# A change to a kernel

A Trainium2 kernel in raw Bass. Each change is traced through the code before it is run; then its result is given, and at the end why.

## The inputs

From the reference program:

~~~python
D_MODEL = 2048
BATCH = 1
SEQ = 128
DEPTH = 1
DEC_BATCH = 1
DEC_SEQ = 256
PAST_LEN = 128
GRID_W = 64
D_MIX = D_MODEL
GLA_WIDTH = D_MIX // 2
GLA_HEADS = 4
GLA_DV = GLA_WIDTH // GLA_HEADS
GLA_DK = GLA_DV // 2
GLA_KDIM = GLA_HEADS * GLA_DK
GLA_RANK = 16
GLA_TAU = 16.0
GLA_CHUNK = 64
HY_WIDTH = D_MIX - GLA_WIDTH
HY_ORDER = 2
HY_SHORT = 3
HY_BANDS = 16
HY_PE_DIM = 1 + 2 * HY_BANDS
HY_FILTER_HIDDEN = 64
HY_TARGET = 1e-2
HY_FAST_PCT = 0.3
HY_SLOW_PCT = 1.5
N_GROUPS = 4
EXP_PER_GROUP = 4
N_EXPERTS = N_GROUPS * EXP_PER_GROUP
TOP_K_IN_GROUP = 2
D_EXPERT = D_MODEL // 4
N_IN_COLS = 2 * GLA_KDIM + 2 * GLA_WIDTH + 2 * GLA_RANK + (HY_ORDER + 1) * HY_WIDTH
EPS = 1e-6
kernel_name = 'hybrid_gla_hyena_hmoe_diffusion_step'
~~~

The reference program's inputs, by name, type and shape:

~~~text
x_prompt: float32 [1, 128, 2048]
x_sample: float32 [1, 256, 2048]
c: float32 [1, 2048]
state_gla_fwd: float32 [1, 1, 4, 128, 256]
state_gla_bwd: float32 [1, 1, 4, 128, 256]
c_ctx: float32 [2048]
w_ada: float32 [1, 2048, 12288]
b_ada: float32 [1, 12288]
g_pre_mix: float32 [1, 2048]
g_post_mix: float32 [1, 2048]
g_pre_ffn: float32 [1, 2048]
g_post_ffn: float32 [1, 2048]
w_in: float32 [1, 2048, 6176]
w_dec_f: float32 [1, 16, 512]
b_dec_f: float32 [1, 512]
w_dec_b: float32 [1, 16, 512]
b_dec_b: float32 [1, 512]
g_gla: float32 [1, 256]
hy_conv_w: float32 [1, 3, 3072]
hy_conv_b: float32 [1, 3072]
hy_w1: float32 [1, 33, 64]
hy_b1: float32 [1, 64]
hy_w2: float32 [1, 64, 64]
hy_b2: float32 [1, 64]
hy_w3: float32 [1, 64, 4096]
hy_freq: float32 [1, 64]
hy_bias: float32 [1, 2, 1024]
g_hy: float32 [1, 1024]
w_out: float32 [1, 2048, 2048]
w_router_grp: float32 [1, 2048, 4]
b_router_grp: float32 [1, 4]
w_router_exp: float32 [1, 2048, 16]
b_router_exp: float32 [1, 16]
w_exp_gate: float32 [1, 16, 2048, 512]
w_exp_up: float32 [1, 16, 2048, 512]
w_exp_down: float32 [1, 16, 512, 2048]
~~~

## The kernel

This version passes the check below. Parts that the changes do not touch are left out, as marked.

~~~python
import math
from contextlib import ExitStack
import numpy as np
import concourse.bass as bass
from concourse import mybir
F32 = mybir.dt.float32
I32 = mybir.dt.int32
ALU = mybir.AluOpType
ACT = mybir.ActivationFunctionType
AX = mybir.AxisListType
P = 128
D = 2048
KT = D // P
SEQ, DEC = 128, 256
NT = (SEQ + DEC) // P
TOK = NT * P
COND = [0, 1, 1]
HEADS, DK, DV, CHUNK = 4, 128, 256, 64
NCH = TOK // CHUNK
# ... lines 20 to 25 left out
NG, EPG = 4, 4
NE = NG * EPG
# ... lines 28 to 34 left out
BLK = 64
MAXB = NE + (2 * TOK - 2) // BLK
# ... lines 37 to 46 left out
def shape_constants():
    ident = np.eye(P, dtype=np.float32)
# ... lines 49 to 85 left out
class Engine:
    def __init__(self, eng, step_sem):
        self.e, self.step, self.n, self.last = eng, step_sem, {}, None
    def op(self, ins, sem=None):
        sem = self.step if sem is None else sem
        ins.then_inc(sem, 1)
        self.n[sem.name] = self.n.get(sem.name, 0) + 1
        self.last = (sem, self.n[sem.name])
    def sync(self):
        self.e.wait_ge(*self.last)
# ... lines 96 to 100 left out
AT_GAIN = AT_MOD + 6 * NCOL
MEM = AT_GAIN + 4 * NCOL
MOE_SLOTS = [0, SLOT, 2 * SLOT, 20480, 30720, 12288, 16384, 34816, 38912]
LOADS_A_EXPERT = 6
def build(nc, T):
    ctx = ExitStack()
    with ctx:
# ... lines 108 to 110 left out
        def S(name):
            if name not in sems:
                sems[name] = ctx.enter_context(nc.semaphore(name))
            return sems[name]
# ... lines 115 to 122 left out
        ones = sb("ones", [P, P])
# ... lines 124 to 131 left out
        wpair = sb("wpair", [P, 2, NT])
        tab_i = sb("tab_i", [P, NE + 1], I32)
# ... lines 134 to 136 left out
        ident, tri = base[:, 0:P], base[:, P:2 * P]
# ... lines 138 to 140 left out
        pos_row = base[:, at_row:at_row + BLK]
# ... lines 142 to 146 left out
        ps = ctx.enter_context(nc.psum_tensor("ps", [P, 8, NCOL], F32))
# ... lines 148 to 206 left out
        r_log, r_ex, r_grp = small(NT, NG + NE), small(2, NT, 4), small(NT, 4)
        r_t4, r_pri, r_oh = small(NT, 4), small(NT, 4), small(2, NT, 4)
        r_top, r_t1, r_pg, r_m2 = small(NT), small(NT), small(NT), small(NT)
        r_one, r_pair, r_slot = small(2, NT, NE), small(NT, NE), small(NT, NE)
        r_nb, r_end, r_first, r_cmp = small(NE), small(NE), small(NE), small(NE, TOK // BLK)
        r_sl, r_n, r_pos = small(2 * NT), small(2 * NT), small(2 * NT)
        r_step, r_blk, r_tok = small(2 * NT, MAXB + 2), small(2 * NT, MAXB + 1), small(2 * NT, BLK)
        r_sel = at(rt_at[0], NT, EPG * NG)
        small(NT * EPG * NG)
        r_here = small(NT, BLK)
        r_share, r_row = small(2 * NT), small(2 * NT)
        r_last = at(AT_GAIN, 2 * NT, BLK)
        scat = attm.rearrange("p a b c -> p (a b c)")[:, 0:NT * P].rearrange("p (t n) -> p t n", t=NT)
# ... lines 220 to 241 left out
        uses, used = {}, {b: [] for b in range(8)}
# ... lines 243 to 245 left out
        def wait_read(eng, reader, key):
            eng.wait_ge(S(f"free_{reader}{uses[key][0]}"), nth_read(reader, key))
        def take(pe, bank, key, readers=("dve",)):
            assert key not in uses, key
            if used[bank]:
                for r in uses[used[bank][-1]][1]:
                    wait_read(pe, r, used[bank][-1])
            uses[key] = (bank, readers, len(used[bank]) + 1)
            used[bank].append(key)
        def filled(key):
            return S(f"full{uses[key][0]}")
        def read(eng, key):
            bank, _, nth = uses[key]
            eng.wait_ge(S(f"full{bank}"), nth)
            return bank
        def freed(reader, key):
            return S(f"free_{reader}{uses[key][0]}")
# ... lines 263 to 272 left out
        def slot_done(ins, key=None):
# ... lines 274 to 277 left out
            else:
                ins.then_inc(filled(key), 1)
# ... lines 280 to 317 left out
        def _(pe):
            mm, tr = nc.tensor.matmul, nc.tensor.transpose
# ... lines 320 to 322 left out
            tr(ps[:, 5, 0:50], rowsA, ident[0:50, 0:50]).then_inc(filled("colA"), 1)
            pe.wait_ge(S("in_rowsB"), 32)
            take(pe, 4, "colB")
            tr(ps[:, 4, 0:96], rowsB, ident[0:96, 0:96]).then_inc(filled("colB"), 1)
            pe.wait_ge(S("in_mlp"), 16 * 9)
            take(pe, 3, "hid1")
            mm(ps[0:HID, 3, 0:TOK], w1s, pe_sb, start=True, stop=True).then_inc(filled("hid1"), 1)
            def ada_sum(m):
# ... lines 331 to 334 left out
                for c in range(2):
                    for j in range(2):
                        r = 32 * (2 * a + j)
                        mi = mm(ps[r:r + 32, bank, b * 256:(b + 1) * 256], one_col[:, c, :],
                                chunk_sums(m)[:, c, j * 256:(j + 1) * 256], start=(c == 0), stop=(c == 1),
                                skip_group_check=True)
                mi.then_inc(filled(key), 1)
            ada_at = [0]
            def ada_step():
# ... lines 344 to 346 left out
                for n in range(8):
# ... lines 348 to 353 left out
                    if k == KT - 1 and n == 3:
                        m.then_inc(filled(key), 1)
                slot_done(m, key if k == KT - 1 else None)
            def x_turn(kt):
# ... lines 358 to 360 left out
                m.then_inc(filled(f"xT{kt}"), 1)
            pe.wait_ge(S("sT_ready"), 2)
            for k in range(KT):
                ada_step()
                if k == KT - 8:
                    pe.wait_ge(S("hid_ready"), 1)
                    take(pe, 3, "hid2")
                    mm(ps[:, 3, 0:TOK], w2s, ftmp[0:HID, 1, :], start=True, stop=True).then_inc(filled("hid2"), 1)
# ... lines 369 to 372 left out
            def mod_columns(q, bank):
# ... lines 374 to 376 left out
                m.then_inc(filled(f"modT{q}"), 1)
# ... lines 378 to 381 left out
            def project_half(key, kind, w, col0, kh, readers=("act",), between=None, banks=(0, 1, 2, 3),
# ... lines 383 to 385 left out
                for m_ in range(n):
# ... lines 387 to 391 left out
                    for k in range(8):
# ... lines 393 to 401 left out
                        if k == 7 and (m_ < n - 1 or kh == 0):
                            if kh == 1:
                                m.then_inc(filled(bk), 1)
# ... lines 405 to 419 left out
            for k in range(KT):
                j = k % 4
                m = mm(ps[32 * j:32 * j + 32, 4, 0:TOK], wlr[:, k, :], hT[:, k, :], start=(k < 4), stop=(k >= KT - 4),
                       skip_group_check=True)
            m.then_inc(filled("lr"), 1)
            wait_read(pe, "act", "lr")
            pe.wait_ge(S("in_dec"), 128)
            for d in range(2):
                for h in range(HEADS):
                    take(pe, 4 + h % 2, f"la{d}{h}", ("act", "dve"))
                    mm(ps[:, 4 + h % 2, 0:TOK], wdec[:, d, h * DK:(h + 1) * DK], lrT,
                       start=True, stop=True).then_inc(filled(f"la{d}{h}"), 1)
# ... lines 432 to 434 left out
            for d in range(2):
                pe.wait_ge(S("ks_ready"), d + 1)
                for t in range(NT):
# ... lines 438 to 440 left out
                    m.then_inc(filled(f"ks{d}{t}"), 1)
            project("g0", "tm", w_in, COL_G)
            def gla_updates(h):
                wait_read(pe, "act", "ks12")
                wait_read(pe, "act", "v1_2")
                for i in range(5):
                    for d in range(2):
# ... lines 448 to 452 left out
                        m.then_inc(filled(f"upd{h}{i}{d}"), 1)
                    if i < 4:
                        yield
            def gla_scores(h, t):
# ... lines 457 to 460 left out
                m.then_inc(filled(f"att{h}{t}"), 1)
            def gla_output(h, t):
# ... lines 463 to 472 left out
                for d, c in inter:
                    r = CHUNK * (c % 2)
                    m = mm(ps[r:r + CHUNK, o, 0:DV], Pb[d][:, h, c * CHUNK:(c + 1) * CHUNK],
                           Sst[:, d, STATE_IN[d][c], :], start=False, stop=(d, c) == inter[-1],
                           skip_group_check=True)
                m.then_inc(filled(f"o{h}{t}"), 1)
# ... lines 479 to 487 left out
            def hy_turn(hb, part, banks=(2, 3, 2), chunk=None):
                for t in range(NT):
                    if t == 0:
                        wait_read(pe, "dve", f"hy{hb}{part}_3")
# ... lines 492 to 496 left out
                    m.then_inc(filled(key), 1)
# ... lines 498 to 500 left out
            def transform(src, table, key, bank, readers):
                take(pe, bank, key, readers)
                mm(ps[:, bank, :], dft[:, table, :], src, start=True, stop=True).then_inc(filled(key), 1)
            def filter_taps(ho):
# ... lines 505 to 507 left out
                for t in range(NT):
                    for d in range(2):
                        half, key = slice(HID * d, HID * (d + 1)), f"f{ho}{t}{d}"
                        take(pe, (7, 4, 5, 6, 7, 4)[2 * t + d], key)
                        mm(ps[:, uses[key][0], :], hdn[half, t * P:(t + 1) * P], w3[half, :], start=True,
                           stop=True).then_inc(filled(key), 1)
            def filter_norms(ho):
                pe.wait_ge(S("absf_ready"), NT * (ho + 1))
                for s, tiles in enumerate(TILES):
                    take(pe, 5 + s, f"norm{ho}{s}")
                    for t in tiles:
                        m = mm(ps[:, 5 + s, :], ones[:, :], fs[:, t, :], start=(t == tiles[0]), stop=(t == tiles[-1]))
                    m.then_inc(filled(f"norm{ho}{s}"), 1)
# ... lines 521 to 536 left out
            def conv_back(ho):
                for t in range(NT):
                    pe.wait_ge(S("Y_ready"), 6 * ho + 2 * t + 2)
                    take(pe, 4 + t, f"c{ho}{t}")
                    for i in range(2):
                        m = mm(ps[:, 4 + t, :], dft[:, BACK + 2 * t + i, :], Yb[:, 2 * t + i, :], start=(i == 0),
                               stop=(i == 1))
                    m.then_inc(filled(f"c{ho}{t}"), 1)
            project_half("g1", "tm", w_in, COL_G + NCOL, 0)
            project_half("g1", "tm", w_in, COL_G + NCOL, 1, head=gla_head(0))
            for hb, part, ho in HYENA_BLOCKS:
                where = (f"hy{hb}{part}", "fm", w_in, COL_HY + part * HYW + hb * HALF)
                both = ("act", "dve")
                if (hb, part) == (0, 0):
# ... lines 551 to 553 left out
                if (hb, part) == (0, 1):
# ... lines 555 to 568 left out
                for _ in hy_turn(hb, part):
                    pass
                conv_ahead(ho)
            def turn_y(g, banks):
                pe.wait_ge(*((S("ygla_ready"), NT * HEADS), (S("yhy_ready"), NT))[g])
                for kt in range(8):
                    bank = banks[kt % 2]
                    take(pe, bank, f"yT{g}{kt}", ("act",))
                    for t in range(NT):
# ... lines 578 to 580 left out
                        m = tr(ps[:, bank, toks], src, ident)
                    m.then_inc(filled(f"yT{g}{kt}"), 1)
# ... lines 583 to 599 left out
            def turn_h2(t):
                pe.wait_ge(S("x2_scaled"), t + 1)
                for g in range(4):
# ... lines 603 to 605 left out
                    take(pe, bank, key, ("act" if g % 2 == 0 else "dve",))
                    for i in range(4):
                        kt = 4 * g + i
                        m = tr(ps[:, bank, i * P:(i + 1) * P], h_tm[:, t, kt * P:(kt + 1) * P], ident)
                    m.then_inc(filled(key), 1)
            def route(t):
                wait_read(pe, "act", f"h2T{t}2")
                wait_read(pe, "dve", f"h2T{t}3")
                if t == 0:
                    pe.wait_ge(S("in_router"), 64)
                    take(pe, 5, "routerT", ("act",))
                toks = slice(t * P, (t + 1) * P)
                for k in range(KT):
                    j = k % 4
                    m = mm(ps[32 * j:32 * j + 32, 5, toks], wr[:, k, :], hT[:, k, toks], start=(k < 4),
                           stop=(k >= KT - 4), skip_group_check=True)
                if t == NT - 1:
                    m.then_inc(filled("routerT"), 1)
            last_w = [None, None]
            def out_last(t, kh):
# ... lines 626 to 628 left out
                if kh == 0:
                    take(pe, bank, key, ("act", "dve"))
                for k in range(8):
                    m = mm(ps[:, bank, :], hT[:, kh * 8 + k, t * P:(t + 1) * P], last_w[kh][:, k, :],
                           start=(kh + k == 0), stop=(kh * 8 + k == KT - 1))
                if t < NT - 1 and kh == 1:
                    m.then_inc(filled(key), 1)
# ... lines 636 to 643 left out
            out_last(2, 1)
            turn_h2(1)
            route(0)
            turn_h2(2)
            route(1)
            route(2)
            def turn_back(t):
                for g in range(4):
                    key, bank = f"h2{t}{g}", (0, 1, 2, 4)[g]
                    take(pe, bank, key, ("act",))
                    for i in range(4):
                        m = tr(ps[:, bank, i * P:(i + 1) * P], hT[:, 4 * g + i, t * P:(t + 1) * P], ident)
                    m.then_inc(filled(key), 1)
            wait_read(pe, "act", "routerT")
            take(pe, 6, "router")
            for t in range(NT):
                m = mm(ps[:, 6, t * 32:t * 32 + 32], rT[:, t * P:(t + 1) * P], total, start=True, stop=True,
                       skip_group_check=True)
            m.then_inc(filled("router"), 1)
            turn_back(0)
# ... lines 664 to 699 stand in the diff
                mm(ps[BLK * a:BLK * (a + 1), 7, 0:MAXB + 1], ones[:, 0:BLK], none_row, start=True, stop=False,
                   skip_group_check=True)
            for i in range(2 * NT):
                for a in range(2):
                    m = mm(ps[BLK * a:BLK * (a + 1), 7, 0:MAXB + 1], r_tok[:, i, :], r_blk[:, i, :], start=False,
# ... lines 705 to 718 stand in the diff
                pe.sem_inc(S(f"used{j}"), 1)
            def weights_in(e, j):
                i = LOADS_A_EXPERT * e + j
                pe.wait_ge(S(f"w{i % len(MOE_SLOTS)}"), 16 * (i // len(MOE_SLOTS) + 1))
            def expert_block(e, b):
                pe.wait_ge(S("he_ready"), b + 1)
                pe.wait_ge(S("x_turned"), b * 2 + 2)
                for kh in range(2):
                    for which in range(2):
                        weights_in(e, 2 * kh + which)
                    for k in range(8):
                        for which in range(2):
                            half = slice(BLK * which, BLK * (which + 1))
                            m = mm(ps[half, 0, :], hgT[:, kh * 8 + k, :], weights(e, 2 * kh + which)[:, k, :],
                                   start=(kh + k == 0), stop=(kh * 8 + k == KT - 1), skip_group_check=True)
                            if k == 7:
                                m.then_inc(S(f"used{2 * kh + which}"), 1)
                pe.wait_ge(S("x_gathered"), b * 16 + 16)
                pe.nop(nofuse=True)
                turn_rows()
                pe.wait_ge(S("he_ready"), b + 2)
                pe.nop(nofuse=True)
                for q in range(4):
                    m = tr(ps[:, 1, q * BLK:(q + 1) * BLK], he[:, q:DE:4], ident[0:BLK, 0:BLK])
                m.then_inc(S("he_turns"), 1)
                pe.wait_ge(S("he_turned"), b + 2)
                pe.wait_ge(S("y_read_act"), b + 1)
                pe.wait_ge(S("y_read_dve"), b + 1)
                for kh in range(2):
                    weights_in(e, 4 + kh)
                    for k in range(2):
                        for n in range(4):
                            half = slice(BLK * (n % 2), BLK * (n % 2 + 1))
                            m = mm(ps[half, 4 + n // 2, :], heT[:, 2 * kh + k, :],
                                   weights(e, 4 + kh)[:, k, n * NCOL:(n + 1) * NCOL],
                                   start=(kh + k == 0), stop=(kh + k == 2), skip_group_check=True)
                    m.then_inc(S(f"used{4 + kh}"), 1)
            first = 0
            for e in range(NE):
                end = pe.value_load(tab_i[0:1, e:e + 1], min_val=1, max_val=MAXB)
# ... lines 759 to 764 stand in the diff
                m.then_inc(S("gates_up"), 1)
            def stored_rows(t, bank, js):
                for j in js:
                    mm(ps[:, bank + j, :], ident[:, :], yga[t][0][:, j * NCOL:(j + 1) * NCOL], start=True, stop=False)
            def kept_rows(t, bank):
                for j in range(4):
                    half = slice(BLK * (j % 2), BLK * (j % 2 + 1))
                    m = mm(ps[:, bank + j, :], scat[half, t, :], ysl[half, j // 2, :], start=False, stop=True)
                    if j % 2 == 1:
                        m.then_inc(S("rows_up"), 1)
            wait_read(pe, "act", "scatter")
            pe.wait_ge(S("x_turned"), nblk * 2 + 2)
            pe.nop(nofuse=True)
            sample_gate()
            pe.wait_ge(S("pairs_joined"), 1)
            stored_rows(ORDER[0], 4, (2, 3))
            pe.wait_ge(S("y_read_act"), nblk + 1)
            pe.wait_ge(S("y_read_dve"), nblk + 1)
            pe.nop(nofuse=True)
            stored_rows(ORDER[0], 4, (0, 1))
# ... lines 785 to 795 left out
        def _(sp):
# ... lines 797 to 828 left out
            def load_weights(e, j):
# ... lines 830 to 833 left out
                i = (LOADS_A_EXPERT * e + j) % len(MOE_SLOTS)
# ... lines 835 to 845 left out
            for t in range(NT):
                if t == NT - 1:
                    sp.wait_ge(filled("h223"), uses["h223"][2])
                    load_weights(1, 2)
                wait_read(sp, "act", f"h2{t}3")
# ... lines 851 to 855 left out
            sp.wait_ge(S("tables_ready"), 1)
            for e in range(NE):
                done = sp.value_load(tab_i[0:1, e:e + 1], min_val=1, max_val=MAXB)
                for j in range(LOADS_A_EXPERT):
                    later = LOADS_A_EXPERT * e + j + len(MOE_SLOTS)
                    if later < LOADS_A_EXPERT * NE:
                        sp.wait_ge(S(f"used{j}"), done + 1)
                        sp.nop(nofuse=True)
                        load_weights(*divmod(later, LOADS_A_EXPERT))
# ... lines 865 to 873 left out
        def _(pool):
# ... lines 875 to 879 left out
            g.op(nc.gpsimd.memset(ones[:, :], 1.0))
# ... lines 881 to 961 left out
            pool.dma_start(wr[:, :, 0:NG], wrg.rearrange("(k p) n -> p k n", p=P)).then_inc(S("in_router"), 16)
            pool.dma_start(wr[:, :, NG:NG + NE], wre.rearrange("(k p) n -> p k n", p=P)).then_inc(S("in_router"), 16)
            pool.dma_start(br[:, 0:NG], T["b_router_grp"].broadcast_to([P, NG])).then_inc(S("in_router"), 16)
            pool.dma_start(br[:, NG:NG + NE], T["b_router_exp"].broadcast_to([P, NE])).then_inc(S("in_router"), 16)
            pool.wait_ge(S("h_stored"), 16 * NT)
            pool.wait_ge(S("tables_ready"), 1)
            wait_read(pool, "dve", "index")
            nblk = pool.value_load(tab_i[0:1, NE - 1:NE], min_val=NE, max_val=MAXB)
# ... lines 970 to 1004 left out
        def _(act):
            a = Engine(act, S("act_step"))
            A = nc.scalar.activation
# ... lines 1008 to 1064 left out
            for d in range(2):
                act.wait_ge(S("decay_sums"), d + 1)
                a.op(A(Pb[d], Bb[d], ACT.Exp, scale=1.0 / TAU), S("decay_exp"))
                a.op(A(Bb[d], Bb[d], ACT.Exp, scale=-1.0 / TAU), S("decay_exp"))
                a.op(A(Tb[d], Tb[d], ACT.Exp, scale=1.0 / TAU), S("decay_exp"))
# ... lines 1070 to 1077 left out
            def head_squares(h, t):
                b = read(act, f"o{h}{t}")
# ... lines 1080 to 1082 left out
                a.op(A(junk, ps[:, b, 0:DV], ACT.Square, accum_out=stat[:, c:c + 1]), freed("act", f"o{h}{t}"))
            def conv_middle(hb, part, m_):
                key, c = f"hy{hb}{part}_{m_}", part * 8 + hb * 4 + m_
                b = read(act, key)
                a.op(A(hyT[:, m_, :], ps[:, b, 0:TOK], ACT.Identity, bias=colB[:, 72 + c:73 + c],
                       scale=colB[:, 24 + c:25 + c]), freed("act", key))
            def rows_out(hb, part, t):
                copy_out(f"zx{hb}{part}{t}", zx[:, part, t, :])
# ... lines 1091 to 1118 left out
            for hb, part, ho in HYENA_BLOCKS[2:]:
                if ho is not None:
                    for t in range(NT):
                        for d in range(2):
                            wait_read(act, "dve", f"f{ho}{t}{d}")
                            a.op(A((fs, Gs)[d][:, t, :], ff[:, t, d, :], ACT.Abs), S("abs_done"))
                for m_ in range(4):
                    conv_middle(hb, part, m_)
# ... lines 1127 to 1130 left out
                for t in range(NT):
                    rows_out(hb, part, t)
# ... lines 1133 to 1136 left out
            def y_columns(g):
                for kt in range(8):
                    key = f"yT{g}{kt}"
                    b = read(act, key)
                    c = 40 + kt % 2 if g == 0 else 32 + kt
                    a.op(A(hT[:, 8 * g + kt, :], ps[:, b, 0:TOK], ACT.Copy, scale=colA[:, c:c + 1]), freed("act", key))
# ... lines 1143 to 1148 left out
            def h_columns2(t, groups=(0, 2)):
                for g in groups:
                    b = read(act, f"h2T{t}{g}")
                    for i in range(4):
                        kt = 4 * g + i
                        a.op(A(hT[:, kt, t * P:(t + 1) * P], ps[:, b, i * P:(i + 1) * P], ACT.Identity,
                               bias=modT[:, 0, COND[t], kt:kt + 1], scale=modT[:, 1, COND[t], kt:kt + 1]),
                             freed("act", f"h2T{t}{g}") if i == 3 else None)
            def norm_tile(t):
                act.wait_ge(S("squares_summed"), t + 1)
                roots(24 + t, 1, D)
                if t == NT - 1:
                    h_columns2(t - 1, (0,))
                    act.wait_ge(S("x2_half"), 1)
                    a.op(A(h_tm[:, t, 0:D // 2], x_sb[:, t, 0:D // 2], ACT.Square, accum_out=stat[:, 31:32]),
# ... lines 1164 to 1169 left out
                    a.op(A(c, c, ACT.Sqrt, bias=stat[:, 63:64], scale=1.0 / D), S("rms"))
# ... lines 1171 to 1177 left out
            for nb in range(4):
                for t in range(NT):
                    key = f"wo{nb}_{t}"
                    b = read(act, key)
# ... lines 1182 to 1185 left out
                    a.op(A(h_tm[:, t, nb * NCOL:(nb + 1) * NCOL], ps[:, b, :], ACT.Square,
                           accum_out=stat[:, c:c + 1]), freed("act", key))
# ... lines 1188 to 1190 left out
            b = read(act, "routerT")
            a.op(A(rT, ps[:, b, 0:TOK], ACT.Copy), freed("act", "routerT"))
            def h_rows(t):
                for g in range(4):
                    b = read(act, f"h2{t}{g}")
                    rows = h_tm[:, t, :].rearrange("q (a p k) -> q a p k", a=2, k=8)[:, :, 32 * g:32 * g + 32, :]
                    a.op(A(rows, ps[:, b, :].rearrange("q (p a k) -> q a p k", a=2, k=8), ACT.Copy),
                         freed("act", f"h2{t}{g}"))
            h_rows(0)
            act.wait_ge(S("exp_arg"), 1)
            a.op(A(r_ex.rearrange("p a t e -> p (a t e)"), r_ex.rearrange("p a t e -> p (a t e)"), ACT.Exp), S("exp_done"))
            h_rows(1)
            h_rows(2)
            def turned(value):
                for i in range(2):
                    act.wait_ge(S("x_turns"), value + i)
                    A(hgT.rearrange("p (a k) s -> p k a s", a=2)[:, 4 * i:4 * i + 4],
                      ps[:, 2 + i, :].rearrange("p (k a s) -> p k a s", k=4, a=2), ACT.Copy).then_inc(S("x_turned"), 1)
            for part in range(2):
                act.wait_ge(S("rows_chosen"), part + 1)
                a.op(A(hg[:, part * NCOL:(part + 1) * NCOL], ps[:, 2 + part, :], ACT.Copy), S("rows_kept"))
            act.wait_ge(S("tables_ready"), 1)
            nblk = act.value_load(tab_i[0:1, NE - 1:NE], min_val=NE, max_val=MAXB)
            act.wait_ge(S("y_filled"), 16 * 4)
            stored = act.value_load(tab_i[0:1, NE:NE + 1], min_val=NE - 1, max_val=MAXB - 1)
# ... lines 1216 to 1223 stand in the diff
                A(sg, ps[BLK:2 * BLK, 0, :], ACT.Silu).then_inc(S("sg_ready"), 1)
            def keep_rows(b):
                act.wait_ge(S("used5"), b + 2)
                act.wait_ge(S("y_stored"), b * 32 + 1)
                A(ysl[:, 0, :], ps[:, 4, :], ACT.Copy).then_inc(S("y_read_act"), 1)
            with act.Fori(0, stored) as b:
                silu(b)
                turned(b * 2 + 4)
                keep_rows(b)
                act.wait_ge(S("y_read_act"), b + 2)
                act.wait_ge(S("y_read_dve"), b + 2)
                rows = y_dram[bass.ds(b * BLK, BLK), :].rearrange("r (a c n) -> r a c n", a=2, c=2)
                for c in range(2):
                    act.dma_start(rows[:, :, c, :], ysl[c * BLK:(c + 1) * BLK, :, :]).then_inc(S("y_stored"), 16)
            def weigh(t):
                act.wait_ge(S(f"y_gathered{t}0"), 16)
                a.op(A(yga[t][0], yga[t][0], ACT.Copy, scale=wpair[:, 0, t:t + 1]), S("y_weighed"))
            def keep_gates():
                act.wait_ge(S("gates_up"), 1)
# ... lines 1243 to 1248 stand in the diff
            keep_gates()
            weigh(ORDER[2])
            for n, t in enumerate(ORDER):
                for half in range(2):
                    act.wait_ge(S("rows_up"), 2 * n + half + 1)
                    bank = (4 if n % 2 == 0 else 0) + 2 * half
                    c = (48 if half == 0 else 32) + t
                    a.op(A(ysq[:, 2 * half:2 * half + 2, :], ps[:, bank:bank + 2, :], ACT.Square,
                           accum_out=stat[:, c:c + 1]), S("rows_squared"))
                a.sync()
                act.wait_ge(S("rows_mean"), n + 1)
                c = stat[:, 32 + t:33 + t]
                a.op(A(c, c, ACT.Sqrt, bias=stat[:, 52 + t:53 + t], scale=1.0 / D), S("rms"))
            act.wait_ge(S("state_out"), 16 * 2 * HEADS)
        @block.vector
        def _(dve):
            v = Engine(dve, S("dve_step"))
            ve = nc.vector
            rms_n = [0]
            def inverse_roots(col, n):
                rms_n[0] += 1
                dve.wait_ge(S("rms"), rms_n[0])
                v.op(ve.reciprocal(stat[:, col:col + n], stat[:, col:col + n]))
                v.sync()
            v.op(ve.memset(stat[:, 62:63], EPS), S("eps_ready"))
            b = read(dve, "colA")
            v.op(ve.tensor_copy(colA[:, :], ps[:, b, 0:50]), freed("dve", "colA"))
            b = read(dve, "colB")
            v.op(ve.tensor_copy(colB[:, :], ps[:, b, 0:96]), freed("dve", "colB"))
            def sine_argument(key, bcol, n_rows):
                b = read(dve, key)
                u, n = ftmp[0:n_rows, 0, :], ftmp[0:n_rows, 1, :]
                v.op(ve.tensor_scalar(u, ps[0:n_rows, b, 0:TOK], fcol[0:n_rows, bcol:bcol + 1], fcol[0:n_rows, 2:3],
                                      ALU.add, ALU.mult),
                     freed("dve", key))
# ... lines 1284 to 1286 left out
                v.op(ve.tensor_scalar(n, n, MAGIC, None, ALU.subtract))
# ... lines 1288 to 1295 left out
            def mod_chunk(m):
                if m == 0:
                    dve.wait_ge(S("in_rows"), 16 * 10)
                b = read(dve, chunk_key(m))
                q, a, h = chunk_place(m)
                r, cols = slice(64 * a, 64 * a + 64), slice(256 * h, 256 * h + 256)
                v.op(ve.tensor_tensor(mod[r, q, cols], mod[r, q, cols], ps[r, b, cols], ALU.add),
                     freed("dve", chunk_key(m)))
            def mod_row(q):
                dve.wait_ge(S("in_rows"), 16 * 10)
                if q < 2:
                    b = read(dve, ADA_KEYS[q])
                    v.op(ve.tensor_tensor(mod[:, q, :], mod[:, q, :], ps[:, b, :], ALU.add), freed("dve", ADA_KEYS[q]))
# ... lines 1309 to 1317 left out
            def ada_steps():
                for m in range(CHUNKS):
# ... lines 1320 to 1323 left out
                    for i in range(PIECES):
                        n = PIECES * m + i
                        dve.wait_ge(S(f"piece{n % 4}"), 32 * (n // 4 + 1))
                        for k in range(2):
                            for c in range(2):
# ... lines 1329 to 1331 left out
                                else:
                                    if c == 0:
                                        v.sync()
                                    last = (k == 1 and c == 1)
                                    v.op(ve.scalar_tensor_tensor(out=o, in0=w, scalar=scale, in1=o, op0=ALU.mult,
                                                                 op1=ALU.add), S("piece_used") if last else None)
                            if i == PIECES - 1 and k == 1:
                                v.sync()
                                dve.sem_inc(S("chunk_ready"), 1)
# ... lines 1341 to 1351 left out
            def mod_columns(q, i):
                b = read(dve, f"modT{q}")
                v.op(ve.tensor_copy(modT[:, i, :, :].rearrange("p c (j m) -> p c j m", j=4),
                                    ps[:, b, :].rearrange("p (m j r) -> p r j m", m=4, j=4)[:, 0:2, :, :]),
                     freed("dve", f"modT{q}"))
# ... lines 1357 to 1366 left out
            for d in range(2):
                for h in range(HEADS):
                    b = read(dve, f"la{d}{h}")
                    wait_read(dve, "act", f"la{d}{h}")
                    v.op(ve.tensor_scalar(Pb[d][:, h, :], ps[:, b, 0:TOK], colA[:, 42 + 4 * d + h:43 + 4 * d + h], 0.0,
                                          ALU.add, ALU.min), freed("dve", f"la{d}{h}"))
            run(4)
            dve.wait_ge(S("pool_const"), 1)
            LAST = (CHUNK - 1, 0)
            chunks = lambda x: x.rearrange("p h (c s) -> p (h c) s", s=CHUNK)
            for d in range(2):
                dve.wait_ge(S("decay_log"), d + 1)
                v.op(ve.tensor_tensor(Pb[d], Pb[d], Tb[d], ALU.subtract))
# ... lines 1380 to 1384 left out
                last = chunks(Bb[d])[:, :, LAST[d]:LAST[d] + 1].to_broadcast([P, HEADS * NCH, CHUNK])
                v.op(ve.tensor_tensor(chunks(Tb[d]), last, chunks(Bb[d]), ALU.subtract), S("decay_sums"))
# ... lines 1387 to 1411 left out
            def state_updates(h):
                for i in range(5):
# ... lines 1414 to 1417 left out
                    for d in range(2):
                        c, old, new = SCAN[d][i]
                        key = f"upd{h}{i}{d}"
                        upd, sem = ps[:, read(dve, key), 0:DV], freed("dve", key)
# ... lines 1422 to 1472 left out
            def filter_sums(ho, meanwhile):
# ... lines 1474 to 1480 left out
                dve.sem_inc(S("taps_read"), 1)
# ... lines 1482 to 1487 left out
                dve.wait_ge(filled(f"norm{ho}1"), uses[f"norm{ho}1"][2])
# ... lines 1489 to 1518 left out
            def long_conv(ho):
                zr, zi = read(dve, f"Z{ho}0"), read(dve, f"Z{ho}1")
                products(ps[:, zr, :], ps[:, zi, :], 0, Yb[:, 0, :], Yb[:, 1, :], temps[0:2],
                         freed("dve", f"Z{ho}0"), freed("dve", f"Z{ho}1"))
                v.op(ve.tensor_tensor(Yb[:, 0, :], Yb[:, 0, :], temps[0], ALU.subtract), S("Y_ready"))
                v.op(ve.tensor_tensor(Yb[:, 1, :], Yb[:, 1, :], temps[1], ALU.add), S("Y_ready"))
                for i in range(2):
                    e = read(dve, f"Z{ho}{2 + 2 * i}")
                    wait_read(dve, "act", f"Z{ho}{3 + 2 * i}")
                    v.op(ve.tensor_tensor(Yb[:, 2 + i, :], ps[:, e, :], temps[2 + i], ALU.add))
                    v.op(ve.tensor_tensor(Yb[:, 4 + i, :], ps[:, e, :], temps[2 + i], ALU.subtract),
                         freed("dve", f"Z{ho}{2 + 2 * i}"))
                v.sync()
                products(Yb[:, 2, :], Yb[:, 3, :], 2, temps[0], temps[2], (temps[1], temps[3]))
                v.op(ve.tensor_tensor(temps[0], temps[0], temps[1], ALU.subtract))
# ... lines 1534 to 1536 left out
                v.op(ve.tensor_tensor(temps[4], temps[4], temps[5], ALU.subtract))
# ... lines 1538 to 1541 left out
                for i, (plus, minus) in enumerate(((temps[0], temps[4]), (temps[2], temps[1]))):
                    v.op(ve.tensor_tensor(Yb[:, 4 + i, :], plus, minus, ALU.subtract), S("Y_ready"))
            def gate_conv(ho):
                if ho == 1:
                    dve.wait_ge(S("state_out"), 32 * HEADS)
                for t in range(NT):
                    b = read(dve, f"c{ho}{t}")
                    dst = zx[:, 0, t, :] if ho % 2 == 0 else z2[:, t, ho // 2, :]
                    v.op(ve.tensor_tensor(dst, ps[:, b, :], zx[:, 1 + ho % 2, t, :], ALU.mult), freed("dve", f"c{ho}{t}"))
# ... lines 1551 to 1575 left out
            for hb, part, ho in HYENA_BLOCKS[2:]:
# ... lines 1577 to 1582 left out
                for m_ in range(4):
                    short_conv(hb, part, m_)
# ... lines 1585 to 1594 left out
            def h_columns2(t, groups=(1, 3)):
                for g in groups:
                    b = read(dve, f"h2T{t}{g}")
                    for i in range(4):
                        kt = 4 * g + i
                        v.op(ve.tensor_scalar(hT[:, kt, t * P:(t + 1) * P], ps[:, b, i * P:(i + 1) * P],
                                              modT[:, 1, COND[t], kt:kt + 1], modT[:, 0, COND[t], kt:kt + 1],
                                              ALU.mult, ALU.add), freed("dve", f"h2T{t}{g}") if i == 3 else None)
            def weigh_rows(nb, t):
                js = slice(nb * NCOL, (nb + 1) * NCOL)
                b = read(dve, f"wo{nb}_{t}")
                v.op(ve.tensor_tensor(y_sb[:, t, js], y_sb[:, t, js], ps[:, b, :], ALU.mult), freed("dve", f"wo{nb}_{t}"))
            def norm_tile(t):
                wait_read(dve, "act", f"wo3_{t}")
                v.op(ve.tensor_reduce(stat[:, 24 + t:25 + t], stat[:, 36 + 4 * t:40 + 4 * t], AX.X, ALU.add),
# ... lines 1610 to 1640 left out
                    for _ in ada:
                        pass
                if nb == 3:
                    mod_chunk(14)
                    mod_chunk(15)
                    mod_columns(4, 1)
                    mod_row(5)
                for t in range(NT):
                    weigh_rows(nb, t)
                    if nb == 3:
                        v.sync()
                        norm_tile(t)
            h_columns2(2)
            for i in range(4):
                v.op(ve.memset(r_pri[:, :, i:i + 1], float(4 - i)))
            b = read(dve, "router")
            lg = ps[:, b, 0:NT * 32].rearrange("p (t e) -> p t e", e=32)[:, :, 0:NG + NE]
            dve.wait_ge(S("in_router"), 64)
            def step(ins, sem=None):
                v.op(ins, sem)
                v.sync()
# ... lines 1662 to 1703 stand in the diff
                                  over_row.unsqueeze(1).to_broadcast([P, NE, TOK // BLK]), ALU.is_gt), freed("dve", "count"))
# ... lines 1705 to 1722 stand in the diff
            v.sync()
            v.op(ve.tensor_tensor(r_blk, r_step[:, :, 0:MAXB + 1], r_step[:, :, 1:MAXB + 2], ALU.subtract))
            step(ve.scalar_tensor_tensor(out=r_pos, in0=r_n, scalar=-float(BLK), in1=r_sl, op0=ALU.mult, op1=ALU.add))
            for i in range(2 * NT):
                v.op(ve.tensor_scalar(r_tok[:, i, :], pos_row, r_pos[:, i:i + 1], tok_less[:, i % NT:i % NT + 1],
                                      ALU.is_equal, ALU.mult), S("slots_ready") if i == 2 * NT - 1 else None)
            v.op(ve.tensor_scalar(tab_i[:, NE:NE + 1], r_end[:, NE - 1:NE], -1.0, None, ALU.add))
            v.sync()
            v.op(ve.tensor_copy(tab_i[:, 0:NE], r_end), S("tables_ready"))
# ... lines 1732 to 1737 stand in the diff
                                      ALU.is_equal, ALU.mult))
            v.sync()
            v.op(ve.tensor_tensor(r_last[:, 0:NT, :], r_last[:, 0:NT, :], r_last[:, NT:2 * NT, :], ALU.add), S("last_rows"))
            b = read(dve, "index")
            v.op(ve.tensor_scalar(idx_i[:, :], ps[:, b, 0:MAXB + 1], 2.0, second_half, ALU.mult, ALU.add),
                 freed("dve", "index"))
            step(ve.tensor_scalar(r_row, r_sl, -1.0, float(Y_ROWS), ALU.mult, ALU.add))
            step(ve.tensor_tensor(r_row, r_row, r_n, ALU.mult))
            step(ve.tensor_tensor(r_row, r_row, r_sl, ALU.add))
            step(ve.tensor_copy(early_i[:, :], r_row), S("slots_split"))
            dve.wait_ge(S("tables_ready"), 1)
            nblk = dve.value_load(tab_i[0:1, NE - 1:NE], min_val=NE, max_val=MAXB)
            for name in ("he_ready", "he_turned", "y_read_dve"):
                dve.sem_inc(S(name), 1)
            def hidden(b):
                dve.wait_ge(S("used3"), b + 2)
                dve.wait_ge(S("sg_ready"), b + 1)
                ve.tensor_tensor(he, sg, ps[0:BLK, 0, :], ALU.mult).then_inc(S("he_ready"), 1)
                dve.wait_ge(S("he_turns"), b + 1)
                ve.tensor_copy(heT.rearrange("p k s -> p (k s)"), ps[:, 1, 0:4 * BLK]).then_inc(S("he_turned"), 1)
# ... lines 1758 to 1761 left out
            stored = dve.value_load(tab_i[0:1, NE:NE + 1], min_val=NE - 1, max_val=MAXB - 1)
# ... lines 1763 to 1765 left out
            def join(n):
# ... lines 1767 to 1770 left out
                v.op(ve.scalar_tensor_tensor(out=y0, in0=y1, scalar=wpair[:, 1, t:t + 1], in1=y0, op0=ALU.mult,
# ... lines 1772 to 1789 left out
            def add_residual(n, parts):
                t = ORDER[n]
                inverse_roots(32 + t, 1)
                for i in range(parts):
                    c = slice(i * (D // parts), (i + 1) * (D // parts))
# ... lines 1795 to 1823 left out
~~~

## The check

Each version is built for the chip and then run in the instruction-level simulator with its race detector on. The run must end, and the outputs must be finite and agree with the reference within bounds. A version can fail by a data race, a semaphore race, a deadlock, NaN or inf, wrong values, a read of memory that it has not written, or a refusal by the build. The simulator fills memory that was never written with NaN and refuses most reads of bytes that still belong to an earlier tile.

## Change 1, to the kernel above

~~~diff
--- before.py
+++ after.py
@@ -664,36 +664,38 @@
             turn_back(1)
             turn_back(2)
             pe.wait_ge(S("pairs_ready"), 1)
-            take(pe, 6, "count")
-            for s in range(NT):
-                m = mm(ps[:, 6, 0:NE], ones[:, :], r_pair[:, s, :], start=(s == 0), stop=(s == NT - 1),
-                       skip_group_check=True)
-            m.then_inc(filled("count"), 1)
             take(pe, 3, "rank")
             for t in range(NT):
                 for s in range(t + 1):
                     m = mm(ps[:, 3, t * NE:(t + 1) * NE], tri if s == t else ones[:, :], r_pair[:, s, :],
                            start=(s == 0), stop=(s == t), skip_group_check=True)
             m.then_inc(filled("rank"), 1)
-            def turn_rows():
-                for i in range(2):
+            take(pe, 6, "count")
+            for s in range(NT):
+                m = mm(ps[:, 6, 0:NE], ones[:, :], r_pair[:, s, :], start=(s == 0), stop=(s == NT - 1),
+                       skip_group_check=True)
+            m.then_inc(filled("count"), 1)
+            def turn_rows(parts=(0, 1)):
+                for i in parts:
                     for q in range(4):
                         m = tr(ps[:, 2 + i, q * P:(q + 1) * P], hg[:, 4 * i + q:D // 2:8], ident[:, :])
                     m.then_inc(S("x_turns"), 1)
             pe.sem_inc(S("x_turns"), 1)
-            wait_read(pe, "act", "h223")
-            for bank in (2, 3):
-                last = used[bank][-1]
+            pe.wait_ge(S("first_rows"), 1)
+            for part in range(2):
+                last = used[2 + part][-1]
                 for r in uses[last][1]:
                     wait_read(pe, r, last)
-            pe.wait_ge(S("first_rows"), 1)
-            for part in range(2):
                 for t in range(NT):
+                    if part == 0:
+                        wait_read(pe, "act", f"h2{t}3")
                     for a in range(2):
                         cols = h_tm[:, t, (2 * a + part) * NCOL:(2 * a + part + 1) * NCOL]
                         m = mm(ps[BLK * a:BLK * (a + 1), 2 + part, :], r_here[:, t, :], cols, start=(t == 0),
                                stop=(t == NT - 1), skip_group_check=True)
                 m.then_inc(S("rows_chosen"), 1)
+            pe.wait_ge(S("rows_kept"), 1)
+            turn_rows((0,))
             pe.wait_ge(S("slots_ready"), 1)
             take(pe, 7, "index")
             for a in range(2):
@@ -705,14 +707,15 @@
                            stop=(i == 2 * NT - 1), skip_group_check=True)
             m.then_inc(filled("index"), 1)
             pe.wait_ge(S("rows_kept"), 2)
-            turn_rows()
-            pe.wait_ge(S("last_rows"), 1)
-            take(pe, 6, "scatter", ("act",))
-            for t in range(NT):
-                for c in range(2):
-                    m = mm(ps[BLK * c:BLK * (c + 1), 6, t * P:(t + 1) * P], r_last[:, t, :], ident[:, :],
-                           start=True, stop=True, skip_group_check=True)
-            m.then_inc(filled("scatter"), 1)
+            turn_rows((1,))
+            def scatter_rows():
+                pe.wait_ge(S("last_rows"), 1)
+                take(pe, 6, "scatter", ("act",))
+                for t in range(NT):
+                    for c in range(2):
+                        m = mm(ps[BLK * c:BLK * (c + 1), 6, t * P:(t + 1) * P], r_last[:, t, :], ident[:, :],
+                               start=True, stop=True, skip_group_check=True)
+                m.then_inc(filled("scatter"), 1)
             pe.wait_ge(S("tables_ready"), 1)
             nblk = pe.value_load(tab_i[0:1, NE - 1:NE], min_val=NE, max_val=MAXB)
             for j in range(LOADS_A_EXPERT):
@@ -759,6 +762,8 @@
                 with pe.Fori(first, end) as b:
                     expert_block(e, b)
                 first = end
+                if e == 0:
+                    scatter_rows()
             def sample_gate():
                 for j in range(4):
                     m = mm(ps[:, j, :], sel[32 * j:32 * j + 2, 1, :], mod[32 * j:32 * j + 2, 5, :], start=True, stop=True)
@@ -1216,8 +1221,6 @@
             act.sem_inc(S("y_read_act"), 1)
             act.sem_inc(S("y_stored"), 1)
             turned(2)
-            b = read(act, "scatter")
-            a.op(A(scat, ps[:, b, 0:NT * P].rearrange("p (t n) -> p t n", t=NT), ACT.Copy), freed("act", "scatter"))
             def silu(b):
                 act.wait_ge(S("used3"), b + 2)
                 act.wait_ge(S("he_ready"), b + 1)
@@ -1243,6 +1246,8 @@
                 a.op(A(gate_sb, ps[:, 0:4, :], ACT.Copy), S("gates_kept"))
             silu(stored)
             turned(stored * 2 + 4)
+            b = read(act, "scatter")
+            a.op(A(scat, ps[:, b, 0:NT * P].rearrange("p (t n) -> p t n", t=NT), ACT.Copy), freed("act", "scatter"))
             weigh(ORDER[0])
             weigh(ORDER[1])
             keep_rows(stored)
@@ -1662,42 +1667,45 @@
             def over(x, n):
                 return x.unsqueeze(2).to_broadcast([P, NT, n])
             step(ve.tensor_tensor(r_log, lg, br.unsqueeze(1).to_broadcast([P, NT, NG + NE]), ALU.add), freed("dve", "router"))
-            def first_largest(x, out, top):
-                step(ve.tensor_reduce(top, x, AX.X, ALU.max))
+            def first_equal(x, out, top):
                 step(ve.tensor_tensor(r_t4, x, over(top, 4), ALU.is_equal))
                 step(ve.tensor_tensor(r_t4, r_t4, r_pri, ALU.mult))
                 step(ve.tensor_reduce(r_t1, r_t4, AX.X, ALU.max))
                 step(ve.tensor_tensor(out, r_t4, over(r_t1, 4), ALU.is_equal))
-            glog, elog = r_log[:, :, 0:NG], r_log[:, :, NG:NG + NE]
-            first_largest(glog, r_grp, r_top)
+            glog, elog, own = r_log[:, :, 0:NG], r_log[:, :, NG:NG + NE], r_log[:, :, 0:EPG]
+            step(ve.tensor_reduce(r_top, glog, AX.X, ALU.max))
+            first_equal(glog, r_grp, r_top)
             step(ve.tensor_tensor(r_ex[:, 0], glog, over(r_top, 4), ALU.subtract))
             for t in range(NT):
                 v.op(ve.tensor_tensor(r_sel[:, t, :].rearrange("p (e g) -> p e g", g=NG),
                                       elog[:, t, :].rearrange("p (g e) -> p e g", g=NG),
                                       r_grp[:, t, :].unsqueeze(1).to_broadcast([P, EPG, NG]), ALU.mult))
             v.sync()
-            step(ve.tensor_reduce(r_ex[:, 1].rearrange("p t e -> p (t e)"), r_sel.rearrange("p t (e g) -> p (t e) g", g=NG),
-                                  AX.X, ALU.add))
-            step(ve.tensor_reduce(r_top, r_ex[:, 1], AX.X, ALU.max))
-            step(ve.tensor_tensor(r_ex[:, 1], r_ex[:, 1], over(r_top, 4), ALU.subtract), S("exp_arg"))
+            step(ve.tensor_reduce(own, r_sel.rearrange("p t (e g) -> p t e g", g=NG), AX.X, ALU.add))
+            step(ve.tensor_reduce(r_top, own, AX.X, ALU.max))
+            step(ve.tensor_tensor(r_ex[:, 1], own, over(r_top, 4), ALU.subtract), S("exp_arg"))
+            first_equal(own, r_oh[:, 0], r_top)
+            step(ve.scalar_tensor_tensor(out=own, in0=r_oh[:, 0], scalar=-3.0e38, in1=own, op0=ALU.mult, op1=ALU.add))
+            step(ve.tensor_reduce(r_m2, own, AX.X, ALU.max))
+            first_equal(own, r_oh[:, 1], r_m2)
+            step(ve.tensor_tensor(r_t4, r_oh[:, 0], r_oh[:, 1], ALU.add))
+            for g in range(NG):
+                gg = r_grp[:, :, g:g + 1].to_broadcast([P, NT, EPG])
+                v.op(ve.tensor_tensor(r_pair[:, :, g * EPG:(g + 1) * EPG], r_t4, gg, ALU.mult),
+                     S("pairs_ready") if g == NG - 1 else None)
+            v.sync()
             dve.wait_ge(S("exp_done"), 1)
             step(ve.tensor_reduce(r_pg, r_ex[:, 0], AX.X, ALU.add))
             step(ve.reciprocal(r_pg, r_pg))
-            first_largest(r_ex[:, 1], r_oh[:, 0], r_top)
-            step(ve.scalar_tensor_tensor(out=r_ex[:, 0], in0=r_oh[:, 0], scalar=-2.0, in1=r_ex[:, 1], op0=ALU.mult,
-                                         op1=ALU.add))
-            first_largest(r_ex[:, 0], r_oh[:, 1], r_m2)
-            for r in range(2):
-                for g in range(NG):
-                    gg = r_grp[:, :, g:g + 1].to_broadcast([P, NT, EPG])
-                    v.op(ve.tensor_tensor(r_one[:, r, :, g * EPG:(g + 1) * EPG], r_oh[:, r], gg, ALU.mult))
-            v.sync()
-            step(ve.tensor_tensor(r_pair, r_one[:, 0], r_one[:, 1], ALU.add), S("pairs_ready"))
-            step(ve.tensor_tensor(r_t1, r_m2, r_top, ALU.add))
-            step(ve.reciprocal(r_t1, r_t1))
-            step(ve.tensor_tensor(r_pg, r_pg, r_t1, ALU.mult))
-            step(ve.tensor_tensor(wpair[:, 0, :], r_pg, r_top, ALU.mult))
-            step(ve.tensor_tensor(wpair[:, 1, :], r_pg, r_m2, ALU.mult))
+            step(ve.tensor_reduce(r_top, r_ex[:, 1], AX.X, ALU.max))
+            step(ve.tensor_tensor(r_t4, r_ex[:, 1], r_oh[:, 1], ALU.mult))
+            step(ve.tensor_reduce(r_m2, r_t4, AX.X, ALU.max))
+            b = read(dve, "rank")
+            rank = ps[:, b, 0:NT * NE].rearrange("p (t e) -> p t e", e=NE)
+            step(ve.tensor_scalar(r_row[:, 0:NT], rank[:, :, 0], float(-BLK), None, ALU.add))
+            for t in range(NT):
+                v.op(ve.tensor_scalar(r_here[:, t, :], pos_row, r_row[:, t:t + 1], r_pair[:, t, 0:1], ALU.is_equal,
+                                      ALU.mult), S("first_rows") if t == NT - 1 else None)
             b = read(dve, "count")
             count = ps[:, b, 0:NE]
             step(ve.tensor_tensor(r_cmp, count.unsqueeze(2).to_broadcast([P, NE, TOK // BLK]),
@@ -1705,18 +1713,17 @@
             step(ve.tensor_reduce(r_nb, r_cmp, AX.X, ALU.add))
             step(ve.tensor_tensor_scan(r_end, ones[:, 0:NE], r_nb, 0.0, ALU.mult, ALU.add))
             step(ve.tensor_tensor(r_first, r_end, r_nb, ALU.subtract))
-            b = read(dve, "rank")
-            rank = ps[:, b, 0:NT * NE].rearrange("p (t e) -> p t e", e=NE)
             step(ve.scalar_tensor_tensor(out=r_slot, in0=r_first.unsqueeze(1).to_broadcast([P, NT, NE]), scalar=float(BLK),
                                          in1=rank, op0=ALU.mult, op1=ALU.add), freed("dve", "rank"))
+            for r in range(2):
+                for g in range(NG):
+                    gg = r_grp[:, :, g:g + 1].to_broadcast([P, NT, EPG])
+                    v.op(ve.tensor_tensor(r_one[:, r, :, g * EPG:(g + 1) * EPG], r_oh[:, r], gg, ALU.mult))
+            v.sync()
             for r in range(2):
                 v.op(ve.tensor_tensor(r_one[:, r], r_one[:, r], r_slot, ALU.mult))
             v.sync()
             step(ve.tensor_reduce(r_sl, r_one.rearrange("p r t e -> p (r t) e"), AX.X, ALU.add))
-            for i in range(2 * NT):
-                v.op(ve.tensor_scalar(r_tok[:, i, :], pos_row, r_sl[:, i:i + 1], float(-BLK), ALU.subtract, ALU.is_equal))
-            v.sync()
-            v.op(ve.tensor_tensor(r_here, r_tok[:, 0:NT, :], r_tok[:, NT:2 * NT, :], ALU.add), S("first_rows"))
             for i in range(2 * NT):
                 v.op(ve.tensor_scalar(r_step[:, i, :], blk_row, r_sl[:, i:i + 1], None, ALU.is_le, ALU.add,
                                       accum_out=r_n[:, i:i + 1]))
@@ -1732,6 +1739,11 @@
             v.op(ve.tensor_scalar(r_first[:, 0:1], r_end[:, NE - 1:NE], float(BLK), float(-BLK), ALU.mult, ALU.add))
             v.sync()
             step(ve.tensor_scalar(r_n, r_sl, r_first[:, 0:1], 1.0, ALU.is_ge, ALU.mult))
+            step(ve.tensor_tensor(r_t1, r_m2, r_top, ALU.add))
+            step(ve.reciprocal(r_t1, r_t1))
+            step(ve.tensor_tensor(r_pg, r_pg, r_t1, ALU.mult))
+            step(ve.tensor_tensor(wpair[:, 0, :], r_pg, r_top, ALU.mult))
+            step(ve.tensor_tensor(wpair[:, 1, :], r_pg, r_m2, ALU.mult))
             step(ve.tensor_tensor(r_share, r_n, wpair.rearrange("p r t -> p (r t)"), ALU.mult))
             for i in range(2 * NT):
                 v.op(ve.tensor_scalar(r_last[:, i, :], pos_row, r_pos[:, i:i + 1], r_share[:, i:i + 1],
~~~

### Trace

1. Hunks in order.
- PE, chosen rows: "rank" (bank 3) is issued before "count" (bank 6). `turn_rows` gains `parts`. The waits on banks 2 and 3 move into the part loop. The wait on `h223` becomes one wait per t. `turn_rows((0,))` is issued after `rows_kept` 1.
- PE, index: `turn_rows((1,))` comes after `rows_kept` 2. The scatter (bank 6, `last_rows`) becomes `scatter_rows`, called after expert 0's loop.
- ACT: the read of "scatter" into `scat` moves from after `turned(2)` to after `turned(stored * 2 + 4)`.
- DVE, router: `own` = `r_log[:, :, 0:EPG]`; the top-2 is taken from logits before Exp; `r_pair` is built by groups; `r_here` comes from `rank` and `r_pair`.
- DVE, slots: `r_one` is built after `r_slot`; the old `r_tok`/`r_here` block is removed.
- DVE, weights: `wpair` is computed after `r_n`.

2. Rank and count. PE fills bank 3, then bank 6; DVE reads rank, then count, then frees rank in the `r_slot` operation. `take(pe, 6, "count")` waits for DVE's read of "router", which is freed by the first router step. Neither order makes PE wait on something DVE does only after a later PE product. This closes.

3. Does `own` destroy `glog` while it is needed? `own` covers columns 0 to 3 of `r_log`, the bytes of `glog`. `glog` is last read in `step(ve.tensor_tensor(r_ex[:, 0], glog, ...subtract))`, synced before `own` is written. `elog` was read into `r_sel` before `v.sync()`. The reduce input is [P, 3, 4, 4] and its output [P, 3, 4], so it stays within a four-dimensional pattern.

4. Top-2 values. `first_equal(own, r_oh[:, 0], r_top)` marks the first maximum. `own` then gets -3.0e38 there, which is finite in fp32; elsewhere it adds a zero. `r_m2` is the second logit and `r_oh[:, 1]` marks it. Between `exp_arg` and `exp_done` DVE touches only `own`, `r_t4`, `r_t1`, `r_oh`, `r_m2` and `r_pair`, while ACT works on `r_ex`. After Exp, `r_top` is max(`r_ex[:, 1]`), and `r_m2` is the maximum of `r_ex[:, 1]` times the one-hot, the second exponential. The values agree with the old algebra.

5. Does `pairs_ready` cover all four group writes? It is attached to g = 3; g = 0, 1, 2 precede it on VectorE, whose queue the Trainium skill (TensorE page) describes as strict FIFO. The VectorE page warns that this engine can read stale data from its own preceding write, but here the DVE reader comes after `v.sync()`, and PE waits on the last write's completion.

6. `r_here`. The old form matched `pos_row == r_sl - 64` for either slot. Expert 0 has first block 0, so its slot equals its rank. Other experts start at block 1 or later, because `min_val=NE` for `nblk` implies a block each. The new form tests `pos_row == rank0 - 64` and multiplies by `r_pair[:, t, 0:1]`. `r_row[:, 0:NT]` is synced first and is rewritten only later for `early_i`. The same selection results.

7. `r_one`, `r_tok`, `wpair`. `r_oh` and `r_grp` are intact when `r_one` is built, and `v.sync()` separates it from the multiply. `r_tok` is written in full before `slots_ready`. `wpair` is finished before `r_share`, and before `early_i` raises `slots_split`. The pool gather that ACT's `weigh` waits for lies in omitted lines; its use of `early_i` would order `wpair`, though the printed lines do not show it.

8. PE's chosen-row matmuls. For part 0, `used[2][-1]` is "h222", read by ACT. For part 1, `used[3][-1]` is "rank", freed by DVE's `r_slot`; that operation needs only count and rank, both issued by PE already. For t = 0, 1, 2 the waits are h203, h213 and h223, the last group of each `h_rows(t)`, so `h_tm` is ready. Bank 3 is not overwritten while rank is being read.

9. Counts. `rows_chosen` goes 1, 2. ACT executes
`act.wait_ge(S("rows_chosen"), part + 1)` and `a.op(A(hg[:, part * NCOL:(part + 1) * NCOL], ps[:, 2 + part, :], ACT.Copy), S("rows_kept"))`.
So `rows_kept` 1 means columns 0..511 of `hg` are written, and `rows_kept` 2 means 512..1023. `x_turns` is 1 from `sem_inc`, 2 after part 0's turns and 3 after part 1's. `turned(2)` waits for 2 and 3, so these counts match.

10. Does `turn_rows((0,))` need only columns 0..511? Its read is `hg[:, 4 * i + q:D // 2:8]` with i = 0 and D // 2 = 1024:
- q = 0 reads columns 0, 8, ..., 504, 512, ..., 1016: 128 columns.
- q = 3 reads 3, 11, ..., 507, 515, ..., 1019.
Each transpose therefore takes 64 columns from the first half and 64 from the second. The 128-column count fits the consumer, since `turned` copies all partitions of `ps[:, 2 + i, :]`. The index i chooses the residue modulo 8, not a 512-column half, whereas ACT's `part` chooses a half.

11. What orders the second half? The only new wait on `rows_kept` is `pe.wait_ge(S("rows_kept"), 1)`. ACT's part 1 copy writes 512..1023 and signals value 2, which PE waits for only before `turn_rows((1,))`, after the index work. Part 1's matmuls precede `turn_rows((0,))` on PE, but they order PE before ACT's copy through `rows_chosen` 2; they do not order ACT's copy before PE's reads. Once `rows_chosen` is 2 and `rows_kept` is 1, ACT's write of `hg[:, 512:1024]` and PE's transpose reads of the same bytes can run together. The architecture page of the Trainium skill says engines are parallel and synchronize only through semaphores. No other printed wait lies between them.

12. Is there also a bank conflict here? PE's turn writes bank 2, whose ACT read is finished by `rows_kept` 1, while ACT reads bank 3. The banks differ. The race is on `hg` in SBUF only.

13. Scatter. PE issues it after expert 0's loop, gated by `last_rows`, with bank 6 free after count. ACT copies it after its last `turned`, and PE's tail waits `wait_read(pe, "act", "scatter")` before `kept_rows`. ACT's `silu(stored)` and last turn need PE blocks that do not wait for scatter. No cycle appears.

14. Weighing. The router arithmetic, slot arithmetic and deferred scatter hold as far as printed. The first fault met is step 11: transposes of part 0 read the upper half of `hg` while ACT's second copy is unordered with them. The missing order is present on every schedule. Wrong block-0 rows, or a read of stale bytes, could follow, but the race detector should name the SBUF pair first. The forecast is a data race.

Verdict before the run: it fails with a data race (chance of passing: 3 in 100).

### Result

The version failed with a data race.

~~~text
RaceCondition: Single-core race (core 0)
WRITE(s_mem) without proper synchronization with prior op READ(s_mem) which is PE instruction #1729, but this WRITE is only synchronized with PE instructions through #1728.
Prior Instruction I-2364 :  PE Matmult wait:S[rows_kept]>=1 out=[dt.float32@ps_set+1024:[[4096, 128], [1, 128]]] in=[dt.float32@s_base_set:[[675, 128], [1, 128]], dt.float32@s_mem_set+45056:[[50176, 128], [8, 128]]] start_tensor_calc=True stop_tensor_calc=True is_transpose=True tile_size=(128, 128) tile_position=(0, 0) 
Current Instruction I-5791 : ACT Activation wait:S[rows_chosen]>=2 out=[dt.float32@s_mem_set+45568:[[50176, 128], [1, 512]]] in=[dt.float32@ps_set+1536:[[4096, 128], [1, 512]], 0, 1, 0] func=ActivationFunctionType.Copy  update:S[rows_kept]++1
~~~

## Trying a fix

Step 11 found this fault, on the addresses of step 10. I-2364 is the transpose gated by `rows_kept` 1, reading `s_mem` from 45056 in steps of 8; I-5791 is ACT's part 1 copy, writing 512 columns from 45568. The first turn needs `rows_kept` 2.

~~~diff
--- before.py
+++ after.py
@@ -695,5 +695,5 @@
                                stop=(t == NT - 1), skip_group_check=True)
                 m.then_inc(S("rows_chosen"), 1)
-            pe.wait_ge(S("rows_kept"), 1)
+            pe.wait_ge(S("rows_kept"), 2)
             turn_rows((0,))
             pe.wait_ge(S("slots_ready"), 1)
~~~

Both ACT copies into `hg` complete before the first transpose, which still comes before the index matmuls. ACT needs only `rows_chosen` 2, raised earlier on PE, so the wait cannot close a cycle. `x_turns` keeps its counts, and the later wait for 2 is merely redundant. The remaining risk is a fault hidden by the first: `scatter_rows` now reads `r_last` after expert 0's loop, and left-out loads may reuse those bytes or wait for the scatter. Chance of passing: 82 in 100.

The patched version passed the check.

The run confirms that waiting for `rows_kept` 2 cures the race with part 0's turns still ahead of the index matmuls. It does not test the other hunks one by one, and the patched version was not run on a chip. It gives up the overlap of part 0's turns with ACT's second copy, and the index matmuls behind them wait too. The turns could instead sit after the index matmuls, behind the wait already there.

## Why change 1 failed

The rule comes from the code, and the runs bear it out: a strided read needs every producer of the columns it touches. Before the change, both turns stood after the wait for `rows_kept` 2, so both copies had landed in `hg` before either turn read it.

A chip could be harmed too: the Trainium skill's architecture page says engines run in parallel and synchronize only through semaphores, so the transposes can take old columns. Not run on a chip.

The trace in hindsight. Steps 10 and 11 decided it, and the run of the patched version supports them: raising that one wait was enough.

Step 6 gives a false reason: "`min_val=NE` for `nblk` implies a block each". A total of at least 16 does not give each expert a block. What the argument needs is expert 0's end of at least 1, which `min_val=1` on `tab_i[0:1, e:e + 1]` declares at e = 0; its conclusion stands.

Step 4's list of what DVE touches between `exp_arg` and `exp_done` is incomplete: DVE also reads `r_top`, `r_pri` and `r_grp` there. None of these is `r_ex`, so its conclusion stands.

Step 13 says that ACT's `silu(stored)` and last turn "need PE blocks that do not wait for scatter". The last block comes after `scatter_rows` in PE's program, so it waits for `last_rows` and for DVE's read of "count". DVE raises both before its `nblk` load, and PE waits for ACT's copy of "scatter" only in the tail, so the conclusion that no cycle appears stands.

Step 14 says "The missing order is present on every schedule"; it is absent on every schedule, since no semaphore supplies it.

Step 7 left the order of `wpair` before `weigh` to omitted lines, as it said. The patched version keeps the router rewrite, the new `r_here` and the late scatter, so the conclusions of steps 2 to 8 and 13 are supported in the simulator only. No second fault was named.

To carry over. When a wait for all parts of a buffer is split into one wait per part, expand the consumer's strided slice and check that each early read stays inside the columns already written. A shared loop index may mean a residue on one side and a contiguous half on the other.
